# A change to a kernel

A Trainium2 kernel in raw Bass. Each change is traced through the code before it is run; then its result is given, and at the end why.

## The inputs

From the reference program:

~~~python
D_MODEL = 1024
BATCH = 1
SEQ = 256
DEPTH = 2
MEM_LEN = 256
DA_HEADS = 8
DA_HEAD_DIM = 64
DA_V_DIM = 2 * DA_HEAD_DIM
DA_WIDTH = DA_HEADS * DA_V_DIM
QK_WIDTH = DA_HEADS * 2 * DA_HEAD_DIM
LAMBDA_INIT_SCALE = 0.1
CONV_WIDTH = 512
CONV_K = 3
MEM_HEADS = 4
MEM_HEAD_DIM = 128
MEM_WIDTH = MEM_HEADS * MEM_HEAD_DIM
N_BRANCH = 3
ROPE_THETA = 10000.0
Q_BLOCK = 128
N_EXPERTS = 16
N_GROUPS = 4
EXPERTS_PER_GROUP = N_EXPERTS // N_GROUPS
TOP_K = 2
D_FF_EXPERT = 512
EXPERT_BLOCK = 128
LN_EPS = 1e-5
RMS_EPS = 1e-5
DEEPNORM_ALPHA = (2 * DEPTH) ** 0.25
DEEPNORM_BETA = (8 * DEPTH) ** -0.25
IN_SIZES = (QK_WIDTH, QK_WIDTH, DA_WIDTH, CONV_WIDTH, CONV_WIDTH, CONV_WIDTH, MEM_WIDTH, N_BRANCH * D_MODEL)
IN_COLS = sum(IN_SIZES)
IN_SPLITS = tuple(sum(IN_SIZES[:i + 1]) for i in range(len(IN_SIZES) - 1))
CTX_LEN = 256
GRID_W = 64
HEAD_DIM = 64
A_Q_HEADS = 6
A_KV_HEADS = 2
F_GROUPS = 4
F_GROUP_CH = 64
C_Q_HEADS = 6
C_KV_HEADS = 2
WINDOW = 128
NORM_EPS = 1e-6
def setup_inputs(seed=0):
    out = dict(first_inputs(seed))
    for name, value in second_inputs(seed + 1).items():
        if name != "x":
            out[name + "_2"] = value
    return out
def setup_inputs(seed=0):
    import zlib
    import numpy as np
    out = dict(_drawn_inputs(seed))
    spreads = {}
    factors = {'mem': 3.428,
     'lambda_q1': 8.0,
     'lambda_k1': 2.909,
     'lambda_q2': 6.58,
     'lambda_k2': 6.841,
     'diff_subln_g': 8.0,
     'w_mem_kv': 3.347,
     'w_br_mem': 3.481,
     'router_bias': 8.0,
     'b_ada_2': 3.621,
     'g_mix_2': 4.895,
     'q_norm_2': 8.0,
     'k_norm_2': 8.0,
     'sink_2': 8.0}
    for name, (base, spread) in spreads.items():
        noise = np.random.default_rng([zlib.crc32(name.encode()), seed]).standard_normal(out[name].shape)
        drawn = base * np.exp(spread * noise) if base else spread * noise
        out[name] = __import__('jax').numpy.asarray(drawn.astype(out[name].dtype))
    for name, factor in factors.items():
        out[name] = (out[name] * factor).astype(out[name].dtype)
    return out
~~~

## The kernel

This version passes the check below. Parts that the changes do not touch are left out, as marked.

~~~python
from contextlib import ExitStack, contextmanager
import math
import concourse.bass as bass
from concourse import mybir
ALU = mybir.AluOpType
ACT = mybir.ActivationFunctionType
F32 = mybir.dt.float32
I32 = mybir.dt.int32
AX_X = mybir.AxisListType.X
P = 128
D = 1024
DC = D // P
T = 256
TC = T // P
DEPTH = 2
# ... lines 16 to 45 left out
RING = 6
TILE = 4096
# ... lines 48 to 88 left out
        before = dict(self.k)
# ... lines 90 to 99 left out
def build(nc, a, out):
    ctx = ExitStack()
    with ctx:
# ... lines 103 to 186 left out
        ring = sb("ring", [P, RING, TILE])
        X = sb("X", [P, DC, 2 * T])
        memT = sb("memT", [P, DC, T])
        AR = sb("arena", [P, 18432])
# ... lines 191 to 193 left out
        before = sb("before", [P, P])
# ... lines 195 to 233 left out
                v = v.rearrange("p (a b c) -> p a b c", a=shape[0], b=shape[1])
            return v
        raw = {"x": xres, "mem": view(2048, TC, D), "ctx_2": view(14848, TC, D)}
        stackA, stackB, stackC = (view(13400 + P * i, P) for i in range(3))
        lamrows = view(13784, 4, DEPTH, 64)
        lamsum = view(14296, 4)
        pos_i = view(14356, T).bitcast(I32)
        ang = view(14656, 6, T)
        qT, kT = view(0, HEADS, T), view(2048, HEADS, T)
        vtok = view(4096, TC, D)
        cbT = qmT = view(6144, CC, T)
        ccT = view(7168, CC, T)
        kmT = [view(7168, CC, T), memT[:, 0:CC, :]]
        zT = view(8192, CC, T + TAPS - 1)
        oT = view(11272, HEADS, T)
        ymT = view(13320, MEM_HEADS, T)
        gates = view(9224, TC, D)
        merged = view(14344, TC, D)
        mergedT = view(0, DC, T)
        conv_sums, key_rows = view(7168, 8, P), view(13320, TC, CONV)
        mem_sums = view(11272, 16, P)
        keys_next = wsums[:, TC * D:TC * D + CC * T].rearrange("p (c t) -> p c t", c=CC)
        early_ctx = view(16896, 4, T)
        x_sums1, x_sums2, o_sums = (view(at_, 16, P) for at_ in (11272, 4096, 6144))
        unit_first, unit_two, unit_three, unit_done = (view(at_, 512) for at_ in (16904, 16392, 17416, 4096))
        probs1 = [view(9224 + 512 * i, 2, 2 * P) for i in range(2)]
        probT1 = [view(10248 + 512 * i, 4, P) for i in range(2)]
        tmp1, tmp2 = view(16392, T), view(16648, T)
        part = view(17920, 512)
        xtok = view(0, TC, D)
        sel = view(2048, TC, EXPERTS, SLOTS)
        selg = view(4096, TC, EXPERTS, SLOTS)
        selT = view(6144, PAIRS, T)
        acc = view(8192, TC, D)
        xg = view(10240, DC, P)
        sig1 = view(11264, FF1)
        hid = view(11776, FF1)
        hidT = view(12288, FF1 // P, P)
        yex = view(12800, D)
        rt = view(13848, 16, TC * EXPERTS)
        onehot = [view(14360, TC, EXPERTS), view(14392, TC, EXPERTS)]
        position = view(14424, TC, EXPERTS)
        gatew = view(14456, TC, EXPERTS)
        selT_pair = view(14592, T)
        h2 = view(0, DC, 2 * T)
        pj = view(4096, 12, 2 * T)
        kswap = view(10240, 2, 2 * T)
        vt2 = view(11264, 2, 4, P)
        probs2 = [view(12288 + 1024 * i, 2, 512) for i in range(2)]
        probT2 = [view(14336 + 1024 * i, 2, 512) for i in range(2)]
        root2 = view(13824, 2 * T)
        squares_h = view(12288, 4, 2 * T)
        four = view(16384, 2, 2 * T)
        tmp3, tmp4 = view(17408, T), view(17664, T)
        sq2 = view(4096, DC, 2 * T)
        ff = view(4096, FC2, 2 * T)
        sig2 = view(15360, 2, 2 * T)
        late_sums = view(4096, 16, P)
        late_rows = view(6144, TC, D)
        o_t1, o_t2, o_t4 = (view(4096 + KH * T * i, KH, T) for i in range(3))
        mix_rows = [view(8192 + D * i, D // T, T) for i in range(2 * TC)]
        mix_diag, down_diag = view(14848, 16, P), view(0, 16, P)
        late_g = [view(6144 + 512 * i, 512) for i in range(TC)]
        late_sig = [view(7168 + 512 * i, 512) for i in range(TC)]
        late_ff = view(8192, FC2, T)
        late_hid = [view(15360 + 512 * i, 512) for i in range(TC)]
        out_tok = view(4096, TC, D)
        ring_flat = ring[:].rearrange("p s n -> p (s n)")
        def spare(start, *shape):
            n = 1
            for k in shape:
                n *= k
            v = ring_flat[:, 3 * TILE + start:3 * TILE + start + n]
# ... lines 307 to 312 stand in the diff
        first_unit_sums = [view(12288 + KH * 2 * P * i, KH, 2 * P) for i in range(3)]
        unit_sums = [wsums[:, KH * 2 * P * i:KH * 2 * P * (i + 1)].rearrange("p (k n) -> p k n", k=KH) for i in range(3)]
        down_rows = [ff[:, 4 * i:4 * i + 4, 0:T] for i in range(2 * TC)]
        first_p, u_two, u_three, ctx_gate = (view(16384 + 512 * i, 512) for i in range(4))
        late_two, late_three = u_two, u_three
        late_x = ctx_gate
        XR = X[:].rearrange("p (a q) t -> p a q t", a=TC)
        gain_rows = [wsums[:, TC * D + D * i:TC * D + D * i + D] for i in range(2)]
        gate_diag = [X[:, :, T + P * i:T + P * i + P] for i in range(2)]
        ff_sums = [view(13824, 12, P), wsums[:, 0:TC * D].rearrange("p (k t) -> p k t", t=P), late_sums]
        dftL = memT[:, 0:4, :]
        dftC = memT[:, 4, :]
        cos2, sin2 = memT[:, 5, :], memT[:, 6, :]
        head_spread, head_pick = memT[:, 7, 0:P], memT[:, 7, P:P + 32]
        final_gain = memT[:, 0:4, :].rearrange("p a b -> p (a b)")
        banks = ctx.enter_context(nc.psum_tensor("banks", [P, 8, 512], F32))
        bank = [banks[:, i, :] for i in range(8)]
        block = ctx.enter_context(nc.Block())
        def lncol(which, l, c, n=1):
            return vecA[:, ds(16 * which + 8 * l + c, n)]
        def row_parts(ap):
            return ap.rearrange("p (q t) -> p q t", t=T)
        def settle(eng):
            eng.sem_inc(s_settled, 1)
        @block.sync
        def _(sp):
            C = Counts("sp")
            for tc in range(TC):
                sp.dma_start(raw["x"][:, tc, :], a["x"][tc * P:tc * P + P, :]).then_inc(s_x[tc], 16)
            sp.sem_inc(s_free, RING)
            at = [0]
            held_by = {s: s - RING for s in range(RING)}
            def block_of(name, row):
                return a[name][ds(row, 1)].rearrange("a p n -> (a p) n")
            def tile(src, slot=None, start=0):
                s = at[0] % RING if slot is None else slot
                sp.wait_ge(s_free, RING + held_by[s] + 1)
                held_by[s] = at[0]
                at[0] += 1
                sp.dma_start(ring[:, s, start:start + src.shape[1]], src).then_inc(s_loaded[s], 16)
            for l in range(DEPTH):
                if l:
                    tile(block_of("w_mem_kv", l * 2))
                for i, c in enumerate(FIRST_TILES[l]):
                    if l == 0 and i == 2:
                        sp.dma_start(raw["mem"], a["mem"].rearrange("(c p) d -> p c d", p=P)).then_inc(s_inputs, 16)
                        sp.wait_ge(s_params, PARAM_DMAS * 16)
                    src = block_of("w_in", l * 16 + c)
                    if l == 0 and i == 0:
                        sp.dma_start(ring[:, 0, 0:TILE // 2], src[:, 0:TILE // 2]).then_inc(s_half_tile, 16)
                        sp.dma_start(ring[:, 0, TILE // 2:TILE], src[:, TILE // 2:TILE]).then_inc(s_loaded[0], 16)
                        held_by[0] = at[0]
                        at[0] += 1
                    else:
                        tile(src)
                tile(block_of("w_br_conv", l))
                if l == 0:
                    for c in (0, 1):
                        tile(block_of("w_mem_kv", l * 2 + c))
                tile(block_of("w_in", l * 16 + 9))
                for c in range(ADA_TILES):
                    tile(block_of("w_ada_2", l * ADA_TILES + c))
                for c in (14, 15):
                    tile(block_of("w_in", l * 16 + c))
                tile(block_of("w_br_mem", l))
                for c in (10, 11):
                    tile(block_of("w_in", l * 16 + c))
                for name in ("w_br_attn", "w_out"):
                    for c in (0, 1):
                        tile(block_of(name, l * 2 + c))
                tile(a["w_in_2"][0] if l == DEPTH - 1 else block_of("w_mem_kv", (l + 1) * 2 + 1))
                for pr in range(PAIRS):
# ... lines 385 to 397 left out
                with sp.If(more >= 1):
                    sp.wait_ge(s_free, at[0] + RING)
                    settle(sp)
                    with sp.Fori(1, T // SLOTS) as rd:
                        with sp.Fori(0, PAIRS) as pr:
                            base = (l * (T // SLOTS - 1) + rd - 1) * PAIRS + pr
                            for i, name in enumerate(("w_exp_gate", "w_exp_up", "w_exp_down")):
                                for e in range(2):
                                    src = block_of(name, l * EXPERTS + pr * 2 + e)
                                    dst = ring[:, 2 * i + e, :]
# ... lines 408 to 498 left out
        def _(pe):
# ... lines 500 to 540 left out
            def slot(s, k, n):
                return ring[:, s, 0:k * n].rearrange("p (k n) -> p k n", k=k)
# ... lines 543 to 704 left out
            def expert_pair(pr, take, done):
# ... lines 706 to 715 left out
                for b, i in ((0, 0), (1, 2)):
                    free(b)
                    w = [slot(take(i + e), DC, FF1) for e in range(2)]
# ... lines 719 to 731 left out
                w = [slot(take(4 + e), FF1 // P, D) for e in range(2)]
# ... lines 733 to 1176 left out
            def down_units():
                for u, places in enumerate(DOWN_PLACES):
                    def quarter(s_):
                        start = down_late if s_ == 5 else 0
                        return ring[:, s_, start:start + FK2 * T].rearrange("p (k n) -> p k n", k=FK2)
# ... lines 1182 to 1296 left out
            def late_tail(out_of, fourier_out):
# ... lines 1298 to 1320 left out
                for u, (width, c0, nc_) in enumerate(LATE_UNITS):
                    s = s_next[0] if u == 1 else next_tile(late.pop(0))
                    wa = ring[:, s, 0:DC * width].rearrange("p (k n) -> p k n", k=DC)
                    if width == 512:
                        wb = slot(s_next[1] if u == 1 else next_tile(late.pop(0)), DC, 512)
                    else:
                        wb = ring[:, s, DC * width:2 * DC * width].rearrange("p (k n) -> p k n", k=DC)
# ... lines 1328 to 1348 left out
            for l in range(DEPTH):
                nt = tokens2(l)
                evicted = {}
                def turned_values(kind):
                    pe.wait_ge(*evicted[V_AT[kind]])
                    transposes([pj[:, V_AT[kind], k * P:k * P + P] for k in range(4)], ring_bank("act"), "act")
# ... lines 1355 to 1385 left out
                def channels(i):
                    pe.wait_ge(*evicted[F_AT[1]])
                    for g in range(2):
                        b = (0, 1)[g] if i == 0 else SCORE_BANKS[len(units) % 2] + g
                        free(b)
                        for tc in range(TC):
                            ins = mm(bank[b][:, tc * T:tc * T + T], pj[:, F_AT[g], i * T + tc * P:i * T + tc * P + P],
# ... lines 1393 to 1409 left out
                for s in range(len(units) + 3):
                    if s < len(units):
# ... lines 1412 to 1419 left out
                        for par in range(2):
                            r = slice(64 * par, 64 * par + 64)
                            keys = pj[:, K_AT[kind], :] if par == (2 * hp + par) // 3 else kswap[:, kind, :]
                            masked = kind and qb < TC and tokens2(l) > T
                            ins = mm(banks[:, SCORE_BANKS[s % 2] + par, 0:n * P],
                                     pj[r, Q_AT[kind] + hp, qb * P:qb * P + P],
# ... lines 1426 to 1470 left out
        def _(act):
            C = Counts("act")
            turn = [0]
            fn = nc.scalar.activation
# ... lines 1475 to 1495 left out
            def take():
                act.wait_ge(s_full["act"], C.next("full_act"))
                b = turn[0] % 2
                turn[0] += 1
                return bank[b]
            def done(ins):
                ins.then_inc(s_read["act"], 1)
            def copy_chunk(dst, n=T, func=ACT.Copy, scale=1.0):
                done(fn(dst, take()[:, 0:n], func, scale=scale))
            def squares(chunks):
                for dst, src in chunks:
                    fn(dst, src, ACT.Square).then_inc(s_square, 1)
            def root(dst):
                act.wait_ge(s_var, C.next("var"))
                fn(dst, dst, ACT.Sqrt).then_inc(s_sqrt, 1)
            def table_of(func):
                act.drain()
                fn(tiny[:, 60:61], ones[:, 0:1], func)
            def row_norm(src, t0, t1):
                act.wait_ge(s_var, C.next("var"))
                fn(rstd[:, t0:t1].unsqueeze(2), moments[:, t0:t1, 1:2], ACT.Sqrt, bias=ln_eps[:]).then_inc(s_sqrt, 1)
                act.wait_ge(s_moments, C.next("moments"))
                for tc in range(t0, t1):
                    fn(src[:, tc, 0:512], src[:, tc, 0:512], ACT.Identity, scale=rstd[:, tc:tc + 1],
                       bias=nbias[:, tc:tc + 1]).then_inc(s_rows_a, 1)
            def turned_rows(which, l, tc, b=6):
                act.wait_ge(s_full["act"], C.next("full_act"))
                for c in range(DC // 2):
                    fn(X[:, c, tc * P:tc * P + P], bank[b][:, c * P:c * P + P], ACT.Identity,
                       scale=lncol(which, l, c), bias=lncol(which + 1, l, c)).then_inc(s_norm, 1)
            def gain_diags(dst, gate):
                for i in range(2):
                    for c in range(DC):
                        fn(dst(i)[:, c, :], ident[:], ACT.Copy, scale=gate(c, i))
# ... lines 1530 to 1536 left out
            def branch_gates():
                n = C.value("unit") - 6
                for nth, tc, half in ((1, 0, 0), (4, 0, 1), (5, 1, 1), (6, 1, 0)):
                    act.wait_ge(s_unit_read, n + nth)
                    g = gates[:, tc, 512 * half:512 * half + 512]
                    fn(g, g, ACT.Sigmoid).then_inc(s_branch_gate, 1)
# ... lines 1543 to 1545 left out
            def expert_pair(pr):
# ... lines 1547 to 1550 left out
                fn(sig1, bank[0][:], ACT.Sigmoid).then_inc(s_sig, 1)
# ... lines 1552 to 1558 left out
            def expert_pairs():
# ... lines 1560 to 1564 left out
                for pr in range(PAIRS):
                    act.wait_ge(s_full["act"], C.next("full_act"))
                    fn(sig1, bank[0][:], ACT.Sigmoid).then_inc(s_sig, 1)
# ... lines 1568 to 1586 left out
            fn(cosT[:], ang[:, 1, :], ACT.Sin).then_inc(s_angle, 1)
            fn(sinT[:], ang[:, 0, :], ACT.Sin).then_inc(s_angle, 1)
            gate_copied(ccT)
            act.drain().then_inc(s_gate_copied, 1)
            def input_turned(dst, t0):
                for c in range(0, DC, 2):
                    done(nc.scalar.copy(dst[:, c:c + 2, t0:t0 + T], take()[:].rearrange("p (c t) -> p c t", c=2)))
            input_turned(memT, 0)
            act.wait_ge(s_lam, 1)
            fn(lamsum, lamsum, ACT.Exp).then_inc(s_lam_exp, 1)
            fn(tiny[:, 16:32], tiny[:, 0:16], ACT.Sigmoid).then_inc(s_lam_exp, 1)
            def keys_copied(l, tc):
                done(nc.scalar.copy(kmT[l][:, :, tc * P:tc * P + P], take()[:].rearrange("p (h t) -> p h t", h=MEM_HEADS)))
            for l in range(DEPTH):
                if l == DEPTH - 1:
                    for c in range(DC):
                        fn(hctx[:, c, :], X[:, c, T:2 * T], ACT.Square).then_inc(s_square, 1)
                    root(part[:, 0:T])
                    for c in range(DC):
                        act.wait_ge(s_scaled, C.next("scaled"))
                        fn(hctx[:, c, :], hctx[:, c, :], ACT.Identity, scale=gmod[:, c, 1:2], bias=ada[:, 0, c, 1:2])
# ... lines 1608 to 1622 left out
                for c in range(MEM_HEADS):
                    copy_chunk(qmT[:, c, :], scale=float(P) ** -0.5)
                if l == 0:
                    keys_copied(l, 1)
                for s in range(len(UNITS1) + 2):
# ... lines 1628 to 1632 left out
                    if s < len(UNITS1):
                        n, o = UNITS1[s][2] * P, 8 * (s % 2)
                        act.wait_ge(s_max, C.next("max"))
                        for c in range(2):
                            ins = fn(probs1[s % 2][:, c, 0:n], bank[SCORE_BANKS[s % 2] + c][:, 0:n], ACT.Exp,
# ... lines 1638 to 1653 left out
                for tc, half in ((0, 0), (0, 1), (1, 1), (1, 0)):
                    done(nc.scalar.copy(mergedT[:, 4 * half:4 * half + 4, tc * P:tc * P + P],
                                        take()[:].rearrange("p (c t) -> p c t", c=4)))
# ... lines 1657 to 1674 left out
                fn(tiny[:, 34:36], tiny[:, 34:36], ACT.Exp).then_inc(s_logit_exp, 1)
# ... lines 1676 to 1710 left out
            def squares2(dst, nt):
                for c in range(DC):
                    fn(dst[:, c, 0:nt], X[:, c, 0:nt], ACT.Square).then_inc(s_square, 1)
            def modulate(nt, shift):
                root(root2[:, 0:nt])
                for c in range(DC):
                    act.wait_ge(s_scaled, C.next("scaled"))
                    for j in range(nt // T):
                        ins = fn(h2[:, c, j * T:j * T + T], h2[:, c, j * T:j * T + T], ACT.Identity,
                                 scale=gmod[:, c, j:j + 1], bias=shift(c, j))
# ... lines 1721 to 1725 left out
            def rows_normed(j, rows):
                act.wait_ge(s_late_rows, C.next("late_rows"))
                for tc in range(TC):
                    fn(rows[TC * j + tc], XR[:, tc, :, j * T:j * T + T], ACT.Square, accum_out=moments[:, tc, 0:1])
                act.drain()
                fn(rstd[:].unsqueeze(2), moments[:, :, 0:1], ACT.Sqrt, scale=1.0 / D,
                   bias=tiny[:, 62:63]).then_inc(s_late_root, 1)
                act.wait_ge(s_late_rstd, C.next("late_rstd"))
                for tc in range(TC):
                    fn(rows[TC * j + tc][:, 0:2, :], XR[:, tc, 0:2, j * T:j * T + T], ACT.Copy,
                       scale=rstd[:, tc:tc + 1]).then_inc(s_late_rows_a, 1)
            def row_chunks(j, banks_, l, shift):
                for tc in range(TC):
                    act.wait_ge(s_full["act"], C.next("full_act"))
                    b, t0 = banks_[tc][1], j * T + tc * P
                    for c in range(DC // 2):
                        fn(h2[:, c, t0:t0 + P], bank[b][:, c * P:c * P + P], ACT.Identity, scale=gmod[:, c, j:j + 1],
                           bias=ada[:, l, shift + c, j:j + 1]).then_inc(s_late_norm_a, 1)
            def seven_products():
# ... lines 1745 to 1756 left out
                for u in range(FU2):
# ... lines 1758 to 1762 left out
                    fn(sig2[:, 0, :], first_p, ACT.Sigmoid).then_inc(s_sig, 1)
# ... lines 1764 to 1766 left out
                    fn(sig2[:, 1, :], ctx_gate, ACT.Sigmoid).then_inc(s_sig, 1)
# ... lines 1768 to 1780 left out
            def late_tail():
                def row_root(tc):
                    act.wait_ge(s_late_rows, C.next("late_rows"))
                    fn(row_parts(late_rows[:, tc, :]), XR[:, tc, :, 0:T], ACT.Square, accum_out=moments[:, tc, 0:1])
                    act.drain()
                    fn(rstd[:, tc:tc + 1], moments[:, tc, 0:1], ACT.Sqrt, scale=1.0 / D,
                       bias=tiny[:, 62:63]).then_inc(s_late_root, 1)
                def row_scaled(tc):
                    act.wait_ge(s_late_rstd, C.next("late_rstd"))
                    fn(row_parts(late_rows[:, tc, 0:512]), XR[:, tc, 0:2, 0:T], ACT.Copy,
                       scale=rstd[:, tc:tc + 1]).then_inc(s_late_rows_a, 1)
                def turned(tc):
                    act.wait_ge(s_full["act"], C.next("full_act"))
                    for c in range(DC // 2):
                        fn(h2[:, c, tc * P:tc * P + P], bank[6][:, c * P:c * P + P], ACT.Identity,
                           scale=gmod[:, c, 0:1], bias=ada[:, DEPTH - 1, 24 + c, 0:1]).then_inc(s_late_norm_a, 1)
                def hidden_turned(u):
                    _, c0, n = LATE_UNITS[u]
                    for tc in range(TC):
                        act.wait_ge(s_full["act"], C.next("full_act"))
                        nc.scalar.copy(late_ff[:, c0:c0 + n, tc * P:tc * P + P],
                                       bank[7][:, 0:n * P].rearrange("p (k t) -> p k t", k=n)).then_inc(s_late_ff, 1)
                act.dma_start(final_gain, a["g_final_2"].partition_broadcast(P)).then_inc(s_late_gain, 16)
                table_of(ACT.Sqrt)
                row_first_copied(512)
                row_root(0)
                row_scaled(0)
                turned(0)
                row_root(1)
                row_scaled(1)
                row_first_copied(512)
                turned(1)
                table_of(ACT.Sigmoid)
                for u, (width, _, _) in enumerate(LATE_UNITS):
                    if u:
                        row_first_copied(width)
                        hidden_turned(u - 1)
                    for tc in range(TC):
                        act.wait_ge(s_late_gate, C.next("late_gate"))
                        fn(late_sig[tc][:, 0:width], late_g[tc][:, 0:width], ACT.Sigmoid).then_inc(s_sig, 1)
                hidden_turned(len(LATE_UNITS) - 1)
                table_of(ACT.Sqrt)
                row_first_copied(512)
                row_root(0)
                row_root(1)
            def context_copy(i):
                act.wait_ge(s_full["act"], C.next("full_act"))
                src = bank[CTX_BANKS[i]][:].rearrange("p (c t) -> p c t", c=2)
                n = 2 * i
                if n == 4:
                    nc.scalar.copy(pj[:, 4, T:2 * T], src[:, 0, :])
                    ins = fn(pj[:, 5, T:2 * T], src[:, 1, :], ACT.Copy, scale=0.125)
                else:
                    ins = fn(pj[:, n:n + 2, T:2 * T], src, ACT.Copy, scale=0.125 if n == 6 else 1.0)
                done(ins)
            act.drain()
            act.wait_ge(s_norm_v, 2 * DEPTH * DC)
            squares2(h2, T)
            for l in range(DEPTH):
                nt = tokens2(l)
                if l == 0:
                    context_copy(2)
                    context_copy(3)
                    modulate(T, lambda c, j: ada[:, 0, c, j:j + 1])
                    nc.scalar.copy(pj[:, 0:4, T:2 * T], early_ctx)
                    for i in range(4, 6):
                        context_copy(i)
                def raw_copy(n):
                    m = proj_tokens(l, n) if l else T
                    copy_chunk(pj[:, n, 0:m], m, scale=0.125 if n in (5, 6, 7) else 1.0)
                def turned_values(kind):
                    copy_chunk(vt2[:, kind, :, :].rearrange("p a b -> p (a b)"), 512)
                for n in range(4):
                    if l and n == 3:
                        row_chunks(1, CTX_TURN_BANKS, l, 0)
                    raw_copy(n)
                act.drain()
# ... lines 1858 to 1870 stand in the diff
                for n in range(8, 12):
                    raw_copy(n)
                    if l == DEPTH - 1 and n < 10:
                        for half in range(2):
                            copy_chunk(gain_rows[n - 8][:, 512 * half:512 * half + 512], 512)
                    if n >= 10:
                        turned_values(n - 10)
                units = pairs2(l)
                fourier = fourier_steps(l, len(units))
                for s in range(len(units) + 2):
                    what, i = fourier.get(s, (None, 0))
                    if what == "channels":
                        for g in range(2):
                            b = (0, 1)[g] if i == 0 else SCORE_BANKS[len(units) % 2] + g
                            act.wait_ge(s_full["act"], C.next("full_act"))
                            done(nc.scalar.copy(four[:, g, :], bank[b][:]))
                    if 0 <= s - 2:
                        n = units[s - 2][4] * P
                        act.wait_ge(s_full["act"], C.next("full_act"))
                        done(nc.scalar.copy(probT2[s % 2][:, :, 0:n], banks[:, TURNED:TURNED + 2, 0:n]))
                    if s < len(units):
                        kind, hp, n, o = units[s][0], units[s][1], units[s][4] * P, 8 * (s % 2)
                        act.wait_ge(s_max, C.next("max"))
                        for par in range(2):
                            ins = fn(probs2[s % 2][:, par, 0:n], banks[:, SCORE_BANKS[s % 2] + par, 0:n], ACT.Exp,
                                     bias=tiny[:, o + par:o + par + 1], accum_out=tiny[:, o + 2 + par:o + 3 + par])
                        if kind:
                            for par in range(2):
                                sink = sinks[:, 6 * l + 2 * hp + par:6 * l + 2 * hp + par + 1]
                                ins = fn(tiny[:, o + 6 + par:o + 7 + par], sink, ACT.Exp, bias=tiny[:, o + par:o + par + 1])
                        ins.then_inc(s_exp, 1)
                if l == 0:
                    seven_products()
                else:
                    late_tail()
        @block.vector
        def _(dve):
            C = Counts("dve")
            turn = [0]
            v = nc.vector
            tt, tsc, stt, drain = v.tensor_tensor, v.tensor_scalar, v.scalar_tensor_tensor, v.drain
            def take():
                dve.wait_ge(s_full["dve"], C.next("full_dve"))
                b = 2 + turn[0] % 2
                turn[0] += 1
                return bank[b]
            def filled():
                dve.wait_ge(s_full["dve"], C.next("full_dve"))
            def done(ins):
                ins.then_inc(s_read["dve"], 1)
            def quads(dst, src, sines):
                for q in range(4):
                    i, o = slice(32 * q, 32 * q + 32), slice(32 * (q ^ 1), 32 * (q ^ 1) + 32)
                    ins = tt(dst[o], src[i], sines[i], ALU.mult)
                return ins
            def variance(b, dst, eps, w, scale=1.0):
                filled()
                done(tsc(dst, bank[b][:, 0:w], scale, eps, ALU.mult, ALU.add))
                drain().then_inc(s_var, 1)
            def inverse(dst):
                dve.wait_ge(s_sqrt, C.next("sqrt"))
                v.reciprocal(dst, dst)
                drain()
            def row_sum(src, sums, i, kh=KH):
                lo, hi, first, second = slice(0, kh), slice(kh, 2 * kh), slice(0, P), slice(P, T)
                part_ = lambda i: sums[:, kh * i:kh * i + kh, :]
                a, b, op = ((src[:, lo, second], src[:, hi, second], ALU.add), (part_(0), src[:, lo, first], ALU.subtract),
                            (src[:, lo, first], src[:, lo, second], ALU.subtract),
                            (src[:, hi, first], part_(1), ALU.subtract))[i]
                drain()
                tt(part_(i), a, b, op)
                if i == 3:
                    drain().then_inc(s_row_sums, 1)
            def unit_tiles(sa, kh):
                if kh == KH:
                    return [ring[:, (sa + i // 2) % RING, 2048 * (i % 2):2048 * (i % 2) + 2048] for i in range(4)]
                w = ring[:, sa, :].rearrange("p (k n) -> p k n", k=2 * kh)
                return [w[:, kh * (i % 2):kh * (i % 2) + kh, 512 * (i // 2):512 * (i // 2) + 512] for i in range(4)]
            def tile_sum(i, sa, kh):
                b11, b21, b12, b22 = unit_tiles(sa, kh)
                out_, a, b = ((b11, b12, b11), (b12, b22, b12), (b22, b22, b11), (b21, b22, b21))[i]
                tt(out_, a, b, ALU.subtract)
                drain().then_inc(s_tile_sums, 1)
            def unit(sa, dst, each=None, more=(), filler=(), kh=KH, second_filled=False):
# ... lines 1955 to 1983 left out
                finished(tt(dst(1, 0), unit_three, bank[4][:], ALU.subtract), 1, 0)
# ... lines 1985 to 1988 left out
            def row_norm(src, t0, t1):
# ... lines 1990 to 1999 left out
                for tc in range(t0, t1):
                    tsc(src[:, tc, 512:D], src[:, tc, 512:D], moments[:, tc, 0:1], rstd[:, tc:tc + 1],
                        ALU.subtract, ALU.mult).then_inc(s_rows_v, 1)
# ... lines 2003 to 2044 left out
            for tc in range(TC):
                for c in (0, 4):
                    done(v.tensor_copy(X[:, c:c + 4, tc * P:tc * P + P], take()[:].rearrange("p (c t) -> p c t", c=4)))
# ... lines 2048 to 2075 left out
            b = take()
# ... lines 2077 to 2088 left out
            def conditions():
                dve.wait_ge(s_lam_exp, 2)
                for l in range(DEPTH):
                    tsc(neglam[:, l:l + 1], lamsum[:, 2 + l:3 + l], lamsum[:, l:l + 1], -LAMBDA_INIT[l],
                        ALU.subtract, ALU.add)
# ... lines 2094 to 2109 left out
            for l in range(DEPTH):
                for dst, scale in ((qT, 0.125), (kT, 1.0)):
                    for h in range(HEADS):
# ... lines 2113 to 2122 left out
                        b = take()
                        stt(tmp1, b[:, 0:T], scale, cosT[:], ALU.mult, ALU.mult)
                        for q in range(4):
                            i, o = slice(32 * q, 32 * q + 32), slice(32 * (q ^ 1), 32 * (q ^ 1) + 32)
                            ins = stt(tmp2[o], b[i, 0:T], scale, sinT[i], ALU.mult, ALU.mult)
# ... lines 2128 to 2136 left out
                for c in range(CC):
                    done(tt(zT[:, c, TAPS - 1:], take()[:, 0:T], ccT[:, c, :], ALU.mult))
# ... lines 2139 to 2230 left out
                for i in range(2 * TC):
                    g = rows(gates)(i // 2, i % 2)
                    done(tt(g, take()[:], g, ALU.mult))
# ... lines 2234 to 2239 left out
                for tc in range(TC):
                    for half in range(2):
                        part_ = xres[:, tc, 512 * half:512 * half + 512]
                        done(stt(part_, part_, ALPHA, take()[:], ALU.mult, ALU.add))
# ... lines 2244 to 2281 left out
                tt(t_(34), t_(32), t_(30), ALU.subtract)
# ... lines 2283 to 2364 left out
            def held(u):
                s_ = u % 3
                dve.wait_ge(s_loaded[s_], 16 * (loads(s_) + 1 + u // 3 + 1))
                return ring[:, s_, :].rearrange("p (k n) -> p k n", k=DC)
            def sums_but_last(w, sums):
                a11, a21, a22 = w[:, 0:KH, 0:2 * P], w[:, 0:KH, 2 * P:4 * P], w[:, KH:DC, 2 * P:4 * P]
                tt(sums[1], a11, a21, ALU.subtract)
# ... lines 2372 to 2374 left out
                tt(sums[0], a21, a11, ALU.subtract)
                drain().then_inc(s_wsum, 1)
            def last_sum(w, sums):
                tt(sums[2], w[:, KH:DC, 0:2 * P], sums[0], ALU.subtract)
# ... lines 2379 to 2410 left out
            def row_unit(u, weights, gains, loaded=None, gains_ready=(None, None), filler=None, x_done=None,
# ... lines 2412 to 2417 left out
                tt(ll, ll, lh, ALU.subtract)
# ... lines 2419 to 2427 left out
                tt(hh, hh, ll, ALU.subtract)
                drain().then_inc(s_tile_sums, 1)
                tt(hl, hl, hh, ALU.subtract)
# ... lines 2431 to 2461 left out
            def mix_units():
                x_, c_ = h2[:, :, 0:T], h2[:, :, T:2 * T]
                drain()
                tt(o_t1, c_[:, 0:KH, :], x_[:, 0:KH, :], ALU.subtract)
                drain()
                tt(o_t2, c_[:, KH:DC, :], o_t1, ALU.subtract)
                tt(c_[:, 0:KH, :], c_[:, KH:DC, :], c_[:, 0:KH, :], ALU.subtract)
                drain()
                tt(o_t4, x_[:, KH:DC, :], o_t2, ALU.subtract)
# ... lines 2471 to 2474 left out
                for u in range(2):
                    w = ring[:, 3 + u, :].rearrange("p (k n) -> p k n", k=DC)
# ... lines 2477 to 2483 left out
            def down_units():
                counts = {s_: loads(s_) + 1 + (FU2 + 2 - s_) // 3 if s_ < 3 else loads(s_) for s_ in (0, 1, 2, 5)}
                for u, places in enumerate(DOWN_PLACES):
# ... lines 2487 to 2490 left out
                    for s_ in places:
                        start = down_late if s_ == 5 else 0
                        weights.append(ring[:, s_, start:start + FK2 * T].rearrange("p (k n) -> p k n", k=FK2))
# ... lines 2494 to 2503 left out
            def seven_products():
# ... lines 2505 to 2509 left out
                for k in range(KH):
                    dve.wait_ge(s_late_norm_a, C.value("late_norm_a") - KH + k + 1)
                    drain()
                    tt(h_t1[:, k, :], hc[:, k, :], hx[:, k, :], ALU.subtract)
                    drain()
                    tt(h_t2[:, k, :], hc[:, k + KH, :], h_t1[:, k, :], ALU.subtract)
                    drain().then_inc(s_tsum, 1)
                tt(hc[:, 0:KH, :], hc[:, KH:DC, :], hc[:, 0:KH, :], ALU.subtract)
                drain().then_inc(s_tsum, 1)
                tt(h_t4, hx[:, KH:DC, :], h_t2, ALU.subtract)
                drain().then_inc(s_tsum, 1)
                for u in range(FU2):
# ... lines 2522 to 2558 left out
                    if u >= FU2 // 2:
                        k0, k1 = max(0, c - FK2), c + 2 - FK2
                        low, high = slice(k0, k1), slice(k0 + FK2, k1 + FK2)
                        tt(ff_t1[:, low, :], fc[:, low, :], fx[:, low, :], ALU.subtract)
                        drain()
                        tt(ff_t2[:, low, :], fc[:, high, :], ff_t1[:, low, :], ALU.subtract)
                        tt(fc[:, low, :], fc[:, high, :], fc[:, low, :], ALU.subtract)
                        drain()
                        tt(ff_t4[:, low, :], fx[:, high, :], ff_t2[:, low, :], ALU.subtract)
                        drain().then_inc(s_tsum, 1)
            def late_tail():
                sub, add, mult = ALU.subtract, ALU.add, ALU.mult
# ... lines 2571 to 2632 left out
                tiles_of = lambda n: [ring[:, s_, n * i:n * i + n] for s_ in (slots.pop(0), slots.pop(0)) for i in range(2)]
# ... lines 2634 to 2653 left out
                for u, (w, _, _) in enumerate(LATE_UNITS):
# ... lines 2655 to 2673 left out
                    def summed():
                        gate_signed(0)
                        if u in (3, 5):
                            block_sums((u - 3) // 2)
                    if w == 512:
                        tiles = tiles_of(2048)
                    else:
                        s_ = slots.pop(0)
                        tiles = [ring[:, s_, 1024 * i:1024 * i + 1024] for i in range(4)]
                    late_unit(tiles, w, gated, second_filled=(u == 0), summed=summed)
                for b, (c0, kh) in enumerate(DOWN_BLOCKS[:2]):
                    tiles = tiles_of(kh * 512)
                    dve.wait_ge(s_late_part, 2 * b + 1)
                    late_tile_sum(0, tiles)
                    late_tile_sum(1, tiles)
                    dve.wait_ge(s_late_part, 2 * b + 2)
                    late_tile_sum(2, tiles)
                    late_tile_sum(3, tiles)
                    if b == 1:
                        block_sums(2)
                def ended(tc, half, a_, b_, op):
                    if (tc, half) == (1, 0):
                        y = late_x
                        tt(y, b_, part(gain_rows[1], 0), mult).then_inc(s_unit_read, 1)
                        drain()
                        tt(x_part(1, 0), x_part(1, 0), row_parts(y), sub)
                        drain().then_inc(s_late_rows, 1)
                        return
                    y = late_two if tc and half else late_x
                    tt(y, a_, b_, op).then_inc(s_unit_read, 1)
                    gained(gain_rows[1], tc, half, y)
                    if (tc, half) == (0, 1):
                        drain().then_inc(s_late_rows, 1)
                    if (tc, half) == (1, 1):
                        tt(late_three, late_three, part(gain_rows[1], 0), mult)
                        drain()
                        tt(x_part(1, 0), x_part(1, 0), row_parts(late_three), add)
                        drain()
                late_unit(tiles_of(2048), 512, ended)
                dve.wait_ge(s_late_gain, 16)
                for tc in range(TC):
                    row_inverse(tc)
                    stt(row_parts(out_tok[:, tc, :]), XR[:, tc, :, 0:T], rstd[:, tc:tc + 1], row_parts(final_gain),
                        mult, mult)
                    drain().then_inc(s_final, 1)
            dve.wait_ge(s_ln_rows, 32)
            dve.wait_ge(s_rows_a, 2 * DEPTH * TC)
            for tc in range(TC):
                tt(rows_gained[:, tc, :], acc[:, tc, :], ln_gain, ALU.mult)
            for l in range(DEPTH):
                nt = tokens2(l)
                if l == 0:
                    rms(T, 4, 0, 8, 4)
                    drain()
                    for tc in range(TC):
                        tt(XR[:, tc, :, 0:T], row_parts(rows_gained[:, tc, :]), row_parts(ln_bias), ALU.add)
                filled()
                for r0, r1, t0, t1 in head_areas(l):
                    ins = tsc(head_roots[r0:r1, t0:t1], bank[4][r0:r1, t0:t1], NORM_EPS, None, ALU.add)
                done(ins)
                drain().then_inc(s_var, 1)
                dve.wait_ge(s_sqrt, C.next("sqrt"))
                for r0, r1, t0, t1 in head_areas(l):
                    v.reciprocal(head_roots[r0:r1, t0:t1], head_roots[r0:r1, t0:t1])
                drain().then_inc(s_head_inv, 1)
                for n in range(4):
                    m = proj_tokens(l, n)
                    filled()
                    done(stt(pj[:, n, 0:m], pj[:, n, 0:m], qk_norm[:, n // 3, l:l + 1], bank[4 + n][:, 0:m],
                             ALU.mult, ALU.mult))
                drain()
                for n in range(8):
# ... lines 2746 to 2754 stand in the diff
                        for q in range(2):
                            v.tensor_copy(kswap[64 * (1 - q):64 * (1 - q) + 64, j, :],
                                          pj[64 * q:64 * q + 64, K_AT[j], :])
                        drain().then_inc(s_rope, 1)
                units = pairs2(l)
                fourier = fourier_steps(l, len(units))
                for s in range(len(units) + 3):
                    if s < len(units):
                        kind, hp, qb, k0, n = units[s]
                        o, b, sink = 8 * (s % 2), SCORE_BANKS[s % 2], sinks[:, 6 * l + 2 * hp:6 * l + 2 * hp + 2]
                        dve.wait_ge(s_scores, C.next("scores"))
                        if kind and qb < TC and tokens2(l) == T:
                            m, c0 = ((causal, P), (behind, 0))[qb]
                            tt(banks[:, b:b + 2, c0:c0 + P], banks[:, b:b + 2, c0:c0 + P],
                               m[:].unsqueeze(1).to_broadcast([P, 2, P]), ALU.add)
                            drain()
                        ins = v.tensor_reduce(tiny[:, o:o + 2], banks[:, b:b + 2, 0:n * P], AX_X, ALU.max, negate=True)
                        if kind:
                            drain()
                            ins = stt(tiny[:, o:o + 2], sink, -1.0, tiny[:, o:o + 2], ALU.mult, ALU.min)
                        ins.then_inc(s_max, 1)
                    if 0 <= s - 1 < len(units):
                        kind, n, o = units[s - 1][0], units[s - 1][4] * P, 8 * ((s - 1) % 2)
                        dve.wait_ge(s_exp, C.next("exp"))
                        if kind:
                            tt(tiny[:, o + 2:o + 4], tiny[:, o + 2:o + 4], tiny[:, o + 6:o + 8], ALU.add)
                            drain()
                        v.reciprocal(tiny[:, o + 4:o + 6], tiny[:, o + 2:o + 4])
                        drain()
                        for par in range(2):
                            p_ = probs2[(s - 1) % 2][:, par, 0:n]
                            ins = tsc(p_, p_, tiny[:, o + 4 + par:o + 5 + par], None, ALU.mult)
                        ins.then_inc(s_probs, 1)
                    what, i = fourier.get(s, (None, 0))
                    if what == "tokens":
                        b = 6 if i == 0 else SCORE_BANKS[(len(units) + 1) % 2]
                        filled()
                        done(v.tensor_copy(h2[:, 3:5, i * T:i * T + T], bank[b][:].rearrange("p (g t) -> p g t", g=2)))
                    if 0 <= s - 3:
                        kind, hp, qb = units[s - 3][0:3]
                        filled()
                        done(v.tensor_copy(h2[:, (0, 5)[kind] + hp, qb * P:qb * P + P], bank[HEADS_OUT[s % 2]][:, 0:P]))
                if l == DEPTH - 1:
                    late_tail()
                    break
                mix_units()
                seven_products()
                down_units()
def _constants(np):
    inv = (10000.0 ** (-np.arange(0, 64, 2, dtype=np.float64) / 64)).astype(np.float32)
    inv_freq = np.tile(inv, 4).reshape(P, 1)
    t = np.arange(T)
    at = 2 * np.pi * (np.outer(t, t) % T) / T
    norm = 1.0 / math.sqrt(T * 64)
    tokens = np.stack([f[c * P:(c + 1) * P] for f in (np.cos(at), -np.sin(at)) for c in range(TC)], axis=1) * norm
    c = np.arange(64)
    ac = 2 * np.pi * (np.outer(c, c) % 64) / 64
    channels = np.zeros((P, 1, 2 * P))
    for g in range(2):
        channels[64 * g:64 * g + 64, 0, 64 * g:64 * g + 64] = np.cos(ac)
        channels[64 * g:64 * g + 64, 0, P + 64 * g:P + 64 * g + 64] = np.sin(ac)
    heads = np.zeros((P, 1, 2 * P))
    for n in range(4):
        heads[32 * n, 0, 0:64] = heads[32 * n + 1, 0, 64:P] = 1.0
    heads[0:64, 0, P] = heads[64:P, 0, P + 1] = 1.0 / 64
    inv2 = (10000.0 ** (-np.arange(0, 32, 2, dtype=np.float64) / 32)).astype(np.float32)
    row, col = (t // 64).astype(np.float32), (t % 64).astype(np.float32)
    ang = np.concatenate([inv2[:, None] * row, inv2[:, None] * col]).astype(np.float64)
    cos = np.tile(np.cos(ang), (4, 1))[:, None]
    sin = np.concatenate([np.sin(ang), -np.sin(ang)] * 2)[:, None]
    return {"inv_freq": inv_freq, "dft_tokens": tokens.astype(np.float32),
            "dft_channels_rope": np.concatenate([channels, cos, sin, heads], axis=1).astype(np.float32)}
IN_2_ORDER = (0, 1, 2, 3, 10, 7, 8, 9, 4, 11, 5, 6)
# ... lines 2828 to 2889 left out
~~~

## The check

Each version is built for the chip and then run in the instruction-level simulator with its race detector on. The run must end, and the outputs must be finite and agree with the reference within bounds. A version can fail by a data race, a semaphore race, a deadlock, NaN or inf, wrong values, a read of memory that it has not written, or a refusal by the build. The simulator fills memory that was never written with NaN and refuses most reads of bytes that still belong to an earlier tile.

## Change 1, to the kernel above

~~~diff
--- before.py
+++ after.py
@@ -307,6 +307,7 @@
             return v.rearrange("p (a b) -> p a b", a=shape[0]) if len(shape) == 2 else v
         ln_gain, ln_bias = ring[:, 5, 0:D], ring[:, 5, D:2 * D]
         rows_gained = ring[:, 5, 2 * D:2 * D + TC * D].rearrange("p (a d) -> p a d", a=TC)
+        swapped = ring[:, 5, 0:4 * T].rearrange("p (c t) -> p c t", c=4)
         ff_t1, ff_t2, ff_t4 = (spare(FK2 * T * i, FK2, T) for i in range(3))
         h_t1, h_t2, h_t4 = (spare(3 * FK2 * T + KH * T * i, KH, T) for i in range(3))
         down_late = 3 * FK2 * T - 2 * TILE
@@ -1858,13 +1859,25 @@
                 for n in range(4):
                     m = proj_tokens(l, n)
                     fn(squares_h[:, n, 0:m], pj[:, n, 0:m], ACT.Square).then_inc(s_square, 1)
+                def halves_swapped(n, src, scale):
+                    for q in range(4):
+                        ins = fn(swapped[32 * (q ^ 1):32 * (q ^ 1) + 32, n - 4, :], src[32 * q:32 * q + 32, :], ACT.Copy,
+                                 scale=scale)
+                    return ins
                 raw_copy(4)
                 act.wait_ge(s_var, C.next("var"))
                 for r0, r1, t0, t1 in head_areas(l):
                     ins = fn(head_roots[r0:r1, t0:t1], head_roots[r0:r1, t0:t1], ACT.Sqrt)
                 ins.then_inc(s_sqrt, 1)
+                if l == 0:
+                    halves_swapped(4, pj[:, 4, 0:T], 1.0)
                 for n in range(5, 8):
-                    raw_copy(n)
+                    if l == 0:
+                        in_bank = take()[:, 0:T]
+                        fn(pj[:, n, 0:T], in_bank, ACT.Copy, scale=0.125)
+                        done(halves_swapped(n, in_bank, 0.125))
+                    else:
+                        raw_copy(n)
                 act.drain().then_inc(s_raw, 1)
                 if l == DEPTH - 1:
                     gain_diags(lambda i: gate_diag[i], lambda c, i: ada[:, l, (16, 40)[i] + c, 0:1])
@@ -2746,9 +2759,14 @@
                     if n == 4:
                         dve.wait_ge(s_raw, C.next("raw"))
                     tt(tmp3, pj[:, n, 0:T], cos2, ALU.mult)
-                    quads(tmp4, pj[:, n, 0:T], sin2)
-                    drain()
-                    tt(pj[:, n, 0:T], tmp3, tmp4, ALU.add)
+                    if l == 0 and n >= 4:
+                        tt(tmp4, swapped[:, n - 4, :], sin2, ALU.mult)
+                        drain()
+                        tt(pj[:, n, 0:T], tmp3, tmp4, ALU.subtract)
+                    else:
+                        quads(tmp4, pj[:, n, 0:T], sin2)
+                        drain()
+                        tt(pj[:, n, 0:T], tmp3, tmp4, ALU.add)
                     drain()
                     if n in (3, 7):
                         j = n // 4
~~~

### Trace

1. The hunks, in order.
   - Hunk 1 adds `swapped = ring[:, 5, 0:4 * T]`, which is slot 5, columns 0 to 1023, viewed as [128, 4, 256].
   - Hunk 2 (ScalarE) adds `halves_swapped`. After the head-root `Sqrt` it is called for chunk 4 from `pj[:, 4, 0:T]`. For chunks 5 to 7 in layer 0 the bank is read once into `pj` and four more times into `swapped`, and the last read carries `done`.
   - Hunk 3 (VectorE) replaces `quads` by one full-width multiply for layer 0, n 4 to 7, and the final `add` by `subtract`. It touches `tmp3`, `tmp4`, `pj`, `swapped` and `sin2`.

2. Is the arithmetic the same? The old `quads` computes `dst[o] = src[i] * sines[i]` with o the quadrant q^1. `_constants` builds `sin` as `[sin, -sin] * 2`, and `ang` has 32 rows, so quadrants 0 to 3 hold +, -, +, -. The new code gives `swapped[q^1] = src[q]`, then `tmp4[q^1] = src[q] * sin2[q^1]`. Since `sin2[q^1] = -sin2[q]`, this is minus the old `tmp4`. `tmp3 - tmp4` equals the old `tmp3 + tmp4`. For q = 0, output quadrant 1: old +sin·x0 is added, new -sin·x0 is subtracted. The values match.

3. Are the scales the same? `raw_copy(4)` has scale 1.0, because the tuple `(5, 6, 7)` excludes 4, and `halves_swapped(4, ..., 1.0)` copies the finished chunk. For 5, 6 and 7 both `pj` and `swapped` get 0.125. Index `n - 4` runs 0, 1, 2, 3 on both sides. At l == 0, `raw_copy` used m = T, so the width is unchanged. This closes.

4. Are the operands legal? The ScalarE copies start at partitions 0, 32, 64 and 96 with 32 partitions each, input quadrant q and output quadrant q^1. The kernel's `quads` has the same partition shape on VectorE. The ScalarE sources are fp32 SBUF or PSUM. The new VectorE multiply has two SBUF inputs starting at partition 0, so the quadrant-mismatch hang in the Trainium skill's VectorE page does not arise from it.

5. Who else owns slot 5, columns 0 to 1023? `ln_gain = ring[:, 5, 0:D]` with D = 1024 is exactly these columns. Its printed reader is VectorE: `tt(rows_gained[:, tc, :], acc[:, tc, :], ln_gain, ALU.mult)`, before the layer loop. `ln_bias` and `rows_gained` start at column 1024 and beyond, so there is no overlap with them. The first `swapped` write comes after `act.wait_ge(s_var, C.next("var"))`. That increment is `drain().then_inc(s_var, 1)` after the head-root `tsc`, later on VectorE than the `ln_gain` reads, with a drain between. The write after read is ordered.

6. What later overwrites the slot? From `ff = view(4096, FC2, 2 * T)` and `sig2 = view(15360, ...)`, FC2 comes to 22 if the two views abut, so FK2 = 11. Then `ff_t4` ends 256 columns into slot 5, and `h_t1` starts there. They are written by VectorE in `seven_products`, after its own reads of `swapped` and after drains. `mix_units` takes slots 3 and 4. The down weights enter slot 5 at `down_late` = 256, the `h_t1` start, so that load has to follow the use of the `h_t` temporaries. The SP lines for it are left out, but the printed overlap with later temporaries gives no early load. No fault shows here.

7. Are the bank reads for n = 5 to 7 released correctly? `take()` waits once and moves the turn once. Five instructions read the bank: one to `pj`, four to `swapped`. `done` sits on the fifth only. `context_copy` for n == 4 has the same shape, two reads with one `done` on the last. The Trainium skill's PSUM page calls the ScalarE queue strict FIFO, so the last read ends after the others. Counts of `s_full` and `s_read` are unchanged: one each per chunk.

8. Does VectorE see `swapped` complete? The n == 4 trip does `dve.wait_ge(s_raw, C.next("raw"))`, and the increment is `act.drain().then_inc(s_raw, 1)`, after all sixteen copies. Trips 5 to 7 follow on the same queue. `tmp4` is written, drained, read by the subtract, and drained again before the next trip. This closes.

9. Is chunk 4's source complete when ScalarE reads it back? The order on ScalarE in layer 0 is:
   - four `Square` with `then_inc(s_square, 1)`;
   - `raw_copy(4)`, which writes `pj[:, 4, 0:T]` and does `s_read["act"]` += 1;
   - `act.wait_ge(s_var, ...)`;
   - `Sqrt` over `head_roots`;
   - `halves_swapped(4, pj[:, 4, 0:T], 1.0)`, which reads the 256 columns just written.

   No `act.drain()` stands between the write and the read. The last drain is before the squares, where it exists so that `squares_h` may read the `pj` chunks copied just before.

10. Could the `s_var` wait cover that write? Its chain is squares, PE head sums into bank 4, VectorE `tsc`, then `s_var`. The `s_square` increments are all issued before `raw_copy(4)`, so they carry nothing about it. The only completion mark of `raw_copy(4)` ahead of the `s_var` wait is `s_read["act"]`, which PE consumes when it reuses that bank, two chunks later (chunk 6). It would be covered only if PE issued chunk 6 ahead of the head sums. Those PE lines are left out. Nothing printed waits on the chunk 4 write before the readback.

11. Do the intervening `Sqrt` instructions order it? They touch `head_roots`, carry no wait on `raw_copy(4)`, and are not a drain. The Trainium skill's VectorE page says a same-engine read after write needs a semaphore, and reports a stale ScalarE accumulator output used as the next op's scale operand. It also reports that one intervening op removed the staleness on VectorE, an observation about timing and not an edge a race detector would count. The kernel itself puts `act.drain()` between `Square` with `accum_out` and the `Sqrt` that reads `moments`. FIFO issue alone is not completion.

12. Chunks 5 to 7 avoid the problem: `halves_swapped(n, in_bank, 0.125)` reads the bank and not `pj`. Only chunk 4 rereads an SBUF result of its own engine. No cycle is added, since no wait was added and no increment was dropped or moved behind another wait, so a deadlock is excluded. Every byte of `swapped` read is written, 4 quadrants × 4 chunks, so no unwritten read follows.

13. Weighing: signs, scales, slot sharing with `ln_gain`, bank release and the hand-over through `s_raw` all hold. The one open access is ScalarE's read of `pj[:, 4, 0:T]` after its own undrained write. Printed lines order it only if an unseen PE order does. The forecast is a reported data race there, with moderate doubt because of the unseen PE order.

Verdict before the run: it fails with a data race (chance of passing: 35 in 100).

### Result

The version failed with a data race.

~~~text
RaceCondition: Single-core race (core 0)
READ(arena) without proper synchronization with prior op WRITE(arena) which is Activation instruction #499, but this READ is only synchronized with Activation instructions through #498.
Prior Instruction I-9191 : ACT Activation wait:S[psum_full_for_act]>=554 out=[dt.float32@arena_set+6144:[[18432, 128], [1, 256]]] in=[dt.float32@banks_set:[[4096, 128], [1, 256]], 0, 1, 0] func=ActivationFunctionType.Copy  update:S[psum_read_by_act]++1
Current Instruction I-9194 : ACT Activation out=[dt.float32@ring_set+806912:[[24576, 32], [1, 256]]] in=[dt.float32@arena_set+6144:[[18432, 32], [1, 256]], 0, 1, 0] func=ActivationFunctionType.Copy 
~~~

## Trying a fix

Step 9 found this fault. I-9191, #499, is `raw_copy(4)` writing `arena_set+6144`, chunk 4 of `pj`; I-9194 is the first copy of `halves_swapped(4, ...)`, which reads it, covered only through #498. The repair needs completion between the two, so a drain directly before the readback.

~~~diff
--- before.py
+++ after.py
@@ -1871,4 +1871,5 @@
                 ins.then_inc(s_sqrt, 1)
                 if l == 0:
+                    act.drain()
                     halves_swapped(4, pj[:, 4, 0:T], 1.0)
                 for n in range(5, 8):
~~~

The drain completes `raw_copy(4)` before all four quadrant copies read chunk 4; the kernel already orders its `accum_out` readbacks this way. Chunks 5 to 7 read only their bank. No semaphore count or space changes, and the drain waits only for ScalarE's own issued work. The remaining risk is a race on slot 5, columns 0 to 1023, with a left-out load or reader that the first report hid. That seems the smaller possibility. Chance of passing: 86 in 100.

The patched version passed the check.

The run confirms that a drain between `raw_copy(4)` and the readback cures the fault; no second fault showed, and the patched version was not run on a chip. The change is kept whole. The drain also waits for the `Sqrt` work on `head_roots`, so that overlap with the first quadrant copy is given up. Chunk 4 could perhaps instead be mended where its bank is read, with both copies taken from the bank as chunks 5 to 7 do. That was not run. It would move the first write of `swapped` ahead of the `s_var` wait that step 5 relies on. Whether the earlier `s_var` wait, in `modulate`, covers the `ln_gain` read would then rest on the left-out lines of `rms`.

## Why change 1 failed

The rule, from the message and in line with the Trainium skill's VectorE page, is that queue order does not make a same-engine read-after-write safe. Before the change ScalarE did not read chunk 4 back here: VectorE did, behind `act.drain().then_inc(s_raw, 1)`. Harm on a chip is not run and unclear: the skill gives stale cases without a wait, but also says one intervening VectorE op removed the staleness, and `Sqrt` work intervenes here.

The trace in hindsight. Steps 9 to 11 decided it. Recounted: 22 for FC2 is (15360 − 4096)/512, `down_late` is 8448 − 8192 = 256, and the copies into `swapped` are 4 · 4 = 16. Step 10 left open whether unseen PE order covered the write; the message settles that it did not. Step 6 rested on left-out SP lines for loads into slot 5, and on reading FC2 from abutting views; the patched version, which keeps that placement, shows no checker fault there. The bank release of step 7 and the sign change of step 2 also stand in the patched version.

To carry over. When an added instruction rereads bytes that its own engine has just written, look for a drain or a wait that covers that very write. A wait whose chain began with earlier instructions, and intervening work on other bytes, do not count.
